# A change to a kernel

A Trainium2 kernel in raw Bass. Each change is traced through the code before it is run; then its result is given, and at the end why.

## The inputs

From the reference program:

~~~python
D_MODEL = 1024
BATCH = 1
SEQ = 512
DEPTH = 2
N_MIXERS = 2
RMS_EPS = 1e-6
ROPE_THETA = 10000.0
NEG_INF = -1e30
N_NSA_LAYERS = (DEPTH + 1) // 2
N_MLA_LAYERS = DEPTH // 2
NSA_HEADS = 16
NSA_HEAD_DIM = D_MODEL // NSA_HEADS
NSA_KV_GROUPS = 4
NSA_HEADS_PER_GROUP = NSA_HEADS // NSA_KV_GROUPS
CMP_LEN = 32
CMP_STRIDE = 16
CMP_CHUNKS = CMP_LEN // CMP_STRIDE
CMP_HIDDEN = 128
SEL_LEN = 64
SEL_RATIO = SEL_LEN // CMP_STRIDE
SEL_TOPK = 16
SEL_FORCE = 1e4
WINDOW = 512
NSA_Q_BLOCK = 64
NSA_Q_DIM = NSA_HEADS * NSA_HEAD_DIM
NSA_KV_DIM = NSA_KV_GROUPS * NSA_HEAD_DIM
NSA_IN_DIM = NSA_Q_DIM + 6 * NSA_KV_DIM + 3 * NSA_HEADS
MLA_HEADS = 8
MLA_NOPE_DIM = 128
MLA_ROPE_DIM = 64
MLA_V_DIM = 128
MLA_Q_LORA = 256
MLA_KV_LORA = 256
MLA_IN_DIM = MLA_Q_LORA + MLA_KV_LORA + MLA_ROPE_DIM
ATTN_Q_BLOCK = 128
MOE_GROUPS = 8
MOE_EXPERTS_PER_GROUP = 8
MOE_EXPERTS = MOE_GROUPS * MOE_EXPERTS_PER_GROUP
MOE_TOP_K = 2
MOE_FF = 256
MOE_BLOCK = 128
~~~

The reference program's inputs, by name, type and shape:

~~~text
x: float32 [1, 512, 1024]
norm_mix: float32 [2, 1024]
norm_ffn: float32 [2, 1024]
nsa_w_in: float32 [1, 1024, 2608]
nsa_cmp_pos: float32 [1, 2, 32, 64]
nsa_cmp_w1: float32 [1, 2, 2048, 128]
nsa_cmp_w2: float32 [1, 2, 128, 64]
nsa_q_norm: float32 [1, 64]
nsa_k_norm: float32 [1, 3, 64]
nsa_w_out: float32 [1, 1024, 1024]
mla_w_in: float32 [1, 1024, 576]
mla_q_lat_norm: float32 [1, 256]
mla_kv_lat_norm: float32 [1, 256]
mla_w_uq: float32 [1, 256, 1536]
mla_w_ukv: float32 [1, 256, 2048]
mla_q_nope_norm: float32 [1, 128]
mla_q_rope_norm: float32 [1, 64]
mla_k_nope_norm: float32 [1, 128]
mla_k_rope_norm: float32 [1, 64]
mla_w_out: float32 [1, 1024, 1024]
moe_w_group: float32 [2, 1024, 8]
moe_b_group: float32 [2, 8]
moe_w_expert: float32 [2, 1024, 64]
moe_b_expert: float32 [2, 64]
moe_w_gate: float32 [2, 64, 1024, 256]
moe_w_up: float32 [2, 64, 1024, 256]
moe_w_down: float32 [2, 64, 256, 1024]
~~~

## The kernel

This version passes the check below. Parts that the changes do not touch are left out, as marked.

~~~python
from contextlib import ExitStack
import numpy as np
import concourse.bass as bass
from concourse import mybir
F32 = mybir.dt.float32
I32 = mybir.dt.int32
BF16 = mybir.dt.bfloat16
F16 = mybir.dt.float16
U32 = mybir.dt.uint32
ALU = mybir.AluOpType
ACT = mybir.ActivationFunctionType
AX = mybir.AxisListType.X
P = 128
D = 1024
S = 512
TILES = S // P
KD = D // P
LAYERS = 2
# ... lines 19 to 22 left out
EXPERTS = GROUPS * PER_GROUP
ROUTER = GROUPS + EXPERTS
TOPK = 2
FF = 256
ROWS = S * TOPK
CHUNKS = ROWS // P
BLOCK = 64
DEAL = 4
# ... lines 31 to 41 left out
DH = 64
# ... lines 43 to 57 left out
ROPE = 64
# ... lines 59 to 67 left out
class Chain:
    def __init__(self, engine, semaphore):
        self.engine, self.semaphore, self.count, self.turn = engine, semaphore, 0, None
# ... lines 71 to 78 left out
        self.turn, self.each, self.before = turn, each, self.count
    def leave(self, turns):
        assert self.count - self.before == self.each, (self.count - self.before, self.each)
        self.turn = None
        self.count = self.before + turns * self.each
    def mark(self, instruction):
        self.count = self.count + 1
# ... lines 86 to 88 left out
def build(nc, a, out, stages):
    with ExitStack() as ctx:
        def sb(name, shape, dt=F32):
            return ctx.enter_context(nc.sbuf_tensor("sb_" + name, shape, dt))
        def sem(name):
            return ctx.enter_context(nc.semaphore(name))
        ps = ctx.enter_context(nc.psum_tensor("ps", [P, 8, 512], F32))
# ... lines 96 to 108 left out
        ones, below, col_no = (sorted_rows[:, ROWS * KD + i * P:ROWS * KD + (i + 1) * P] for i in range(3))
# ... lines 110 to 114 left out
        moe_gain = sb("moe_gain", [P, LAYERS, KD])
        x_block = sb("x_block", [P, 2, BLOCK, KD])
# ... lines 117 to 140 left out
        pos = sb("pos", [P, TOPK, TILES])
        pos_u = sb("pos_u", [P, TOPK * TILES], U32)
        wt = sb("wt", [P, TOPK, TILES])
        count = sb("count", [P, 6, EXPERTS])
# ... lines 145 to 149 left out
        row_of = sb("row_of", [P, EXPERTS], U32)
        row_now = sb("row_now", [P, 2], U32)
# ... lines 152 to 155 left out
        def xs_in(c):
            return xsT[:, c * P:(c + 1) * P, :].rearrange("p n k -> p (n k)")
        block_flat = x_block[:, :, :, :].rearrange("p b n k -> p (b n k)")
        pick = block_flat[:, 0:3 * TILES * EXPERTS].rearrange("p (i t e) -> p i t e", i=3, t=TILES)
        place = block_flat[:, 3 * TILES * EXPERTS:4 * TILES * EXPERTS].rearrange("p (t e) -> p t e", t=TILES)
# ... lines 161 to 166 stand in the diff
        token_no = sb("token_no", [P, TOPK, TILES])
        token_of = sb("token_of", [P, CHUNKS], U32)
        kept_end = sb("kept_end", [P, 2])
# ... lines 170 to 172 left out
        x_dram = nc.dram_tensor("kept_rows", (S, D), F32, kind="Internal").ap()
        h_dram = nc.dram_tensor("token_rows", (S, D), F32, kind="Internal").ap()
        ys_dram = nc.dram_tensor("expert_rows", (ROWS, D), F32, kind="Internal").ap()
        scratch = sorted_space
# ... lines 177 to 364 left out
        dve_step = sem("dve_step")
        router_loaded = sem("router_loaded")
        logits_done = sem("logits_done")
        group_shift = sem("group_shift")
        group_exp = sem("group_exp")
        picks_ready = sem("picks_ready")
# ... lines 371 to 383 stand in the diff
        chunk_turned = sem("chunk_turned")
        xsT_act = sem("xsT_act")
        xsT_dve = sem("xsT_dve")
        weights_loaded = [sem(f"weights_loaded{i}") for i in range(SLOTS)]
        down_part_loaded = [sem(f"down_part_loaded{u}") for u in range(PARTED)]
        block_ready = sem("block_ready")
        up_done = sem("up_done")
        silu_done = sem("silu_done")
# ... lines 392 to 400 left out
        ex = [{n: sem(f"extra{l}_{n}") for n in
               ("loaded", "block", "up", "silu", "hid", "turned", "hidT", "down", "y", "written")}
              for l in range(LAYERS)]
        stored = sem("stored")
        PHASES = 2 * LAYERS
        OUT_PARTS = 2 * TILES
        UP_BANKS = (0, 3)
# ... lines 408 to 413 stand in the diff
        KV_AT = (1, 2, 4, 5)
        SPREAD_AT = 3
# ... lines 416 to 421 left out
        NSA_SMALL = 16 * 6
        def squared(n, t):
# ... lines 424 to 429 stand in the diff
            return (4, 6, 5, 7)[t]
        def mla_bank(u):
# ... lines 432 to 453 left out
        def _(sp):
            def moe_loads(l):
# ... lines 456 to 509 left out
                with sp.If(n > 0):
                    sp.wait_ge(down_done, done + SENT)
                    sp.sem_inc(ex[l]["down"], 1)
                    with sp.Fori(0, n) as q:
                        e = sp.value_load(extra_t[0:1, l, 0, bass.ds(q, 1)], min_val=0, max_val=EXPERTS - 1)
                        sp.wait_ge(ex[l]["down"], q + 1)
                        expert_weights(sp, l, e, SHIFT).then_inc(ex[l]["loaded"], 16)
                    sp.wait_ge(ex[l]["down"], n + 1)
                    sp.sem_inc(y_seen, 1)
            mixers = [0]
            def mla_loads():
                sp.wait_ge(down_done, EXPERTS - 4)
                sp.dma_start(w_in, a["mla_w_in"].rearrange("(p k) n -> p k n", k=KD)).then_inc(mla_in_loaded, 16)
                sp.wait_ge(down_done, EXPERTS)
                sp.dma_start(mla_cols[:, :], a["mla_cols"]).then_inc(small_loaded, 16)
# ... lines 525 to 531 stand in the diff
                mixers[0] += 1
                sp.dma_start(mla_w_out, a["mla_w_out"]).then_inc(out_loaded, 16)
            def nsa_loads():
# ... lines 535 to 556 left out
                for part in range(ROWS // S):
                    sp.dma_start(ys_dram[part * S:(part + 1) * S, :], a["x"]).then_inc(rows_filled, 16)
# ... lines 559 to 576 left out
        def _(pool):
# ... lines 578 to 582 left out
            step(pool.affine_select(out=ident[:, :], in_=ones[:, :], compare_op=ALU.is_equal, fill=0.0,
                                    base=0, pattern=[[-1, P]], channel_multiplier=1))
            step(pool.affine_select(out=below[:, :], in_=ones[:, :], compare_op=ALU.is_gt, fill=0.0,
                                    base=0, pattern=[[1, P]], channel_multiplier=-1))
            step(pool.iota(falling[:, :], pattern=[[-1, 8]], base=8, channel_multiplier=0,
                           allow_small_or_imprecise_dtypes=True))
            step(pool.iota(expert_no[:, :], pattern=[[1, EXPERTS]], base=0, channel_multiplier=0,
                           allow_small_or_imprecise_dtypes=True))
            pool.iota(part_no[:, :], pattern=[[0, 1]], base=0, channel_multiplier=1,
                      allow_small_or_imprecise_dtypes=True).then_inc(consts_ready, 1)
            step(pool.iota(code_no[:, :], pattern=[[-1, EXPERTS]], base=GROUPS * PER_GROUP + PER_GROUP, channel_multiplier=0,
                           allow_small_or_imprecise_dtypes=True))
            step(pool.iota(col_no[:, :], pattern=[[1, P]], base=0, channel_multiplier=0,
                           allow_small_or_imprecise_dtypes=True))
            step(pool.iota(chunk_no[:, :], pattern=[[P, CHUNKS]], base=0, channel_multiplier=0,
# ... lines 598 to 603 stand in the diff
            def load_router(l):
                pool.dma_start(w_router[:, :, :], a["moe_w_router"][l]).then_inc(router_loaded, 16)
                pool.dma_start(b_router[:, :], a["moe_b_router"][l:l + 1, :].partition_broadcast(P)).then_inc(router_loaded, 16)
                pool.dma_start(router_gain[:, :], a["router_gain"][l]).then_inc(router_loaded, 16)
            def unit_scales(u):
# ... lines 609 to 613 left out
                pool.tensor_tensor(unit_ms[:, u % 2, :], unit_ms[:, u % 2, :],
                                   minus_half[:, 0:1].to_broadcast([P, SHARE + 2]), ALU.pow).then_inc(u_scales, 1)
            def nsa_scales():
                for u in range(UNITS):
                    unit_scales(u)
                    if u == 0:
                        pool.dma_start(moe_gain[:, :, :], a["moe_gain"]).then_inc(moe_gain_loaded, 16)
                        pool.dma_start(block_place[:, :], a["block_place"]).then_inc(moe_gain_loaded, 16)
# ... lines 622 to 625 left out
            def latent_scales(t):
# ... lines 627 to 630 left out
                pool.tensor_tensor(c_ms[:, :, t], c_ms[:, :, t], minus_half[:, 0:1].to_broadcast([P, 3]),
                                   ALU.pow).then_inc(c_scales, 1)
            def mla_scales():
                latent_scales(TILES - 1)
                for u in range(MLA_UNITS):
# ... lines 636 to 645 stand in the diff
                pool.wait_ge(tables_ready, l + 1)
                for j in range(2):
                    pool.dma_start(extra_t[0:1, l, j, :], extra_i[0:MAX_EXTRA, j:j + 1]).then_inc(extra_made, 16)
                if l + 1 < LAYERS and 3 in stages:
                    load_router(l + 1)
                if l == 0:
                    pool.wait_ge(rows_filled, 16 * (ROWS // S))
                with pool.Fori(0, SENT_PAIRS) as i:
                    for u in range(2):
                        pool.wait_ge(y_ready, i * 2 + (l * SENT + u + 1))
                        pool.sem_inc(y_seen, 1)
                        pool.indirect_dma_start(
                            out=ys_dram.rearrange("r (j n) -> (r j) n", j=2),
                            out_offset=bass.IndirectOffsetOnAxis(ap=row_now[:, u:u + 1], axis=0),
                            in_=y_sb[:, u, :], in_offset=None, bounds_check=2 * ROWS - 1, oob_is_err=False
# ... lines 661 to 665 left out
                pool.wait_ge(block_ready, base + EXPERTS)
                for t in range(TILES):
                    for k in range(TOPK):
                        c = k * TILES + t
                        pool.indirect_dma_start(
                            out=y_at(l + 1, c), out_offset=None, in_=ys_dram,
                            in_offset=bass.IndirectOffsetOnAxis(ap=pos_u[:, c:c + 1], axis=0),
                            bounds_check=ROWS - 1, oob_is_err=False
                        ).then_inc(rows_landed[c], 16)
# ... lines 675 to 700 left out
        def _(act):
            norms = [0]
            turns = [0]
            def turned_half(m, t):
                bank = 2 * (t % 2) if m in FFN_TURNS else kept_bank(t)
                act.wait_ge(h_turned, 2 * (TILES * m + t) + 1)
                nc.scalar.copy(hT_of[(m + 1) // 2][:, 0:4, t * P:(t + 1) * P],
                               ps[:, bank, :].rearrange("p (k n) -> p k n", k=4)).then_inc(hT_act, 1)
            def norm_squares(layer=None, between=None):
# ... lines 710 to 736 left out
                if layer is not None:
                    def send(t):
                        act.wait_ge(rstd_ready, n * TILES + t + 1)
                        act.wait_ge(x_kept, 16 * (TILES * layer + t + 1))
                        act.wait_ge(h_turned, 2 * (TILES * m + t) + 2)
                        nc.scalar.activation(x[:, t, :], x[:, t, :], ACT.Copy, scale=rstd[:, t:t + 1]).then_inc(h_ready, 1)
                        act.wait_ge(h_ready, TILES * layer + t + 1)
                        act.dma_start(h_dram[t * P:(t + 1) * P, :], x[:, t, :]).then_inc(
# ... lines 745 to 757 left out
            def moe_act(l):
# ... lines 759 to 763 left out
                base = l * EXPERTS
                def gate(done, u):
                    act.wait_ge(up_done, done + 1)
                    nc.scalar.activation(silu[:, :], ps[:, UP_BANKS[u], 0:P], ACT.Silu).then_inc(silu_done, 1)
                def turn_hidden(done):
# ... lines 769 to 789 stand in the diff
                        gate(done, u)
                        turn_hidden(done)
                n = act.value_load(extra_n[0:1, l:l + 1], min_val=0, max_val=MAX_EXTRA)
                s = ex[l]
                with act.If(n > 0):
# ... lines 795 to 797 left out
                    with act.Fori(0, n) as q:
                        row = act.value_load(extra_t[0:1, l, 1, bass.ds(q, 1)], min_val=0, max_val=ROWS - BLOCK)
# ... lines 800 to 804 left out
                        for j in range(2):
                            act.dma_start(ys_dram[bass.ds(row, BLOCK), j * 512:(j + 1) * 512],
                                          y_sb[j * BLOCK:(j + 1) * BLOCK, 0, :]).then_inc(s["written"], 16)
# ... lines 808 to 814 left out
                act.wait_ge(block_ready, base + EXPERTS)
# ... lines 816 to 818 left out
            def mla_act():
# ... lines 820 to 824 left out
                def latent_squares(t):
# ... lines 826 to 828 left out
                    for j, (lo, hi) in enumerate(((0, LORA), (LORA, 2 * LORA), (2 * LORA, MLA_IN))):
                        bank = ps[:, kept_bank(t), lo:hi] if j < 2 else ps[:, kept_bank(t) + 1, 0:ROPE]
# ... lines 831 to 842 left out
                def unit_rows(u):
                    pair, t = u // TILES, u % TILES
                    bank = mla_bank(u)
# ... lines 846 to 897 left out
            def nsa_act():
# ... lines 899 to 917 left out
                def unit_columns(u, part):
                    g, t = u // TILES, u % TILES
                    bank = turn_banks(u)[part]
                    if part == 0:
                        act.wait_ge(u_turned, u + 1)
                        nc.scalar.copy(qk_T[:, g, :, t * P:(t + 1) * P],
                                       ps[:, bank, :].rearrange("p (b n) -> p b n", b=4)).then_inc(qk_taken, 1)
# ... lines 925 to 928 left out
                    nc.scalar.copy(qn_T[:, g % 2, :, t * P:(t + 1) * P],
                                   ps[:, bank, 0:2 * P].rearrange("p (b n) -> p b n", b=2)).then_inc(qn_taken, 1)
                def gelu():
                    act.wait_ge(cmp_products, 1)
                    nc.scalar.copy(cmp_bias[:, :].unsqueeze(2), ps[:, 6:8, KV_GROUPS * N_CMP:KV_GROUPS * N_CMP + 1]).then_inc(cmp_values, 1)
# ... lines 934 to 1004 left out
        def _(pe):
# ... lines 1006 to 1030 left out
            def turn_sums(l, n, t, half):
                x = x_of[l]
                pe.wait_ge(out_added, l * OUT_PARTS + 2 * t + half + 1)
                if t >= 2:
                    pe.wait_ge(hT_dve if half else hT_act, n * TILES + t - 1)
# ... lines 1036 to 1039 left out
            def logits(l, n, t, half):
# ... lines 1041 to 1045 left out
                pe.wait_ge(hT_dve if half else hT_act, n * TILES + t + 1)
# ... lines 1047 to 1049 left out
                if half == 1:
                    last.then_inc(logits_done, 1)
            def count_tile(l, t):
                pe.wait_ge(picks_ready, l * TILES + t + 1)
                nc.tensor.matmul(ps[:, 6, t * EXPERTS:(t + 1) * EXPERTS], below[:, :], pick[:, 2, t, :],
                                 start=(t == 0), stop=(t == 0))
                later = TILES - t
                last = nc.tensor.matmul(ps[:, 6, (t + 1) * EXPERTS:(TILES + 1) * EXPERTS].rearrange("p (t e) -> p t e", t=later),
                                        ones[:, :], pick[:, 2, t:t + 1, :].to_broadcast([P, later, EXPERTS]),
                                        start=(t == 0), stop=(t == TILES - 1))
                last.then_inc(counted, 1)
            def keep_busy(n):
                for _ in range(n):
# ... lines 1063 to 1074 stand in the diff
                def up(n, c, turn):
                    u = c % SLOTS
                    pe.wait_ge(block_ready, n + (base + 1))
                    pe.wait_ge(weights_loaded[u], (turn + (loads(u) + (PARTS[u] - 1) * (l + 1) + 1)) * 16)
                    expert(slot(l, u), x_block[:, c % 2], UP_BANKS[c % 2]).then_inc(up_done, 1)
                def turn_hidden(n):
                    pe.wait_ge(hid_done, n + (base + 1))
                    nc.tensor.transpose(ps[:, 1, 0:P], hid[:, :], ident[:, :]).then_inc(hid_turned, 1)
                def finish(n, c):
                    pe.wait_ge(hidT_ready, n + (base + 1))
                    if c % SLOTS < PARTED and c >= SLOTS:
                        pe.wait_ge(down_part_loaded[c % SLOTS], 16 * (l + 1))
                    expert_down(slot(l, c % SLOTS)).then_inc(down_done, 1)
                def down(n, c):
# ... lines 1089 to 1119 stand in the diff
                with pe.Fori(0, turns) as i:
                    for c in range(FIRST, FIRST + turn):
                        up(i * turn + (c + 1), c + 1, i * 2 + (c + 1) // SLOTS)
                        down(i * turn + c, c)
                for n in range(FIRST + turns * turn, SENT - 2):
                    up(n + 1, n + 1, (n + 1) // SLOTS)
                    down(n, n)
                n = SENT - 2
                down(n, n)
                up(n + 1, n + 1, (n + 1) // SLOTS)
                down(n + 1, n + 1)
                s = ex[l]
                pe.wait_ge(tables_ready, l + 1)
                n = pe.value_load(extra_n[0:1, l:l + 1], min_val=0, max_val=MAX_EXTRA)
                with pe.If(n > 0):
                    with pe.Fori(0, n) as q:
                        pe.wait_ge(s["block"], q + 1)
                        pe.wait_ge(s["loaded"], q * 16 + 16)
                        expert(slot(l, SHIFT), x_block[:, 0], UP_BANKS[0]).then_inc(s["up"], 1)
# ... lines 1139 to 1142 left out
                        expert_down(slot(l, SHIFT)).then_inc(s["down"], 1)
# ... lines 1144 to 1176 left out
            def project_out(w, layer):
                pe.wait_ge(o_out, PAIRS + layer * MLA_PAIRS)
# ... lines 1179 to 1181 left out
                turn = norms[0]
# ... lines 1183 to 1192 left out
                for t in range(TILES):
                    product(t, 0, range(KD // 2))
                    if t >= 1:
                        turn_sums(layer, turn, t - 1, 1)
                    product(t, 0, range(KD // 2, KD))
                    if t >= 1:
                        logits(layer, turn, t - 1, 0)
                        logits(layer, turn, t - 1, 1)
                    product(t, 1, range(KD // 2))
                    turn_sums(layer, turn, t, 0)
                    product(t, 1, range(KD // 2, KD))
                    if t >= 1:
                        count_tile(layer, t - 1)
                logits(layer, turn, TILES - 1, 0)
                turn_sums(layer, turn, TILES - 1, 1)
# ... lines 1208 to 1214 stand in the diff
                def turn_latents(t):
                    pe.wait_ge(c_ready, t + 1)
                    for j in range(4):
# ... lines 1218 to 1237 left out
                def unit_rows(u, part):
                    pair, t = u // TILES, u % TILES
                    bank = mla_bank(u)
# ... lines 1241 to 1287 left out
                def scores(s):
                    pair, t = s // TILES, s % TILES
                    n, bank = (t + 1) * P, mla_score_bank(s)
# ... lines 1291 to 1344 left out
            def nsa_pe():
# ... lines 1346 to 1389 left out
                def unit_columns(u, part):
                    bank = turn_banks(u)[part]
# ... lines 1392 to 1432 left out
                def cmp_scores(g):
                    bank = cmp_banks(g)[0]
# ... lines 1435 to 1443 left out
                def cmp_turn(g):
                    bank = cmp_banks(g)[1]
# ... lines 1446 to 1471 left out
                def scores(s):
                    pair, kind, t = s // PAIR_STEPS, s // TILES % 2, s % TILES
                    g, c, n, bank = pair // 2, pair % 2, (t + 1) * P, score_bank(s)
# ... lines 1475 to 1500 left out
                def weigh(s):
                    pair, kind, t = s // PAIR_STEPS, s // TILES % 2, s % TILES
                    g, bank = pair // 2, out_bank(pair)
# ... lines 1504 to 1546 left out
        def _(dve):
# ... lines 1548 to 1550 left out
            def turned_half(m, t):
                bank = 2 * (t % 2) if m in FFN_TURNS else kept_bank(t)
                dve.wait_ge(h_turned, 2 * (TILES * m + t) + 2)
                nc.vector.tensor_copy(hT_of[(m + 1) // 2][:, 4:8, t * P:(t + 1) * P],
                                      ps[:, bank + 1, :].rearrange("p (k n) -> p k n", k=4)).then_inc(hT_dve, 1)
# ... lines 1556 to 1560 left out
            def pick_tile(l, t):
# ... lines 1562 to 1574 left out
                step(v.scalar_tensor_tensor(out=masked, in0=falling[:, :].unsqueeze(2).to_broadcast([P, 8, 8]), scalar=best,
                                            in1=le, op0=ALU.is_equal, op1=ALU.mult))
                step(v.tensor_reduce(e_val, masked.rearrange("p g e -> p e g"), AX, ALU.add))
                step(v.max(top8[:, t, :], e_val))
                step.mark(v.scalar_tensor_tensor(out=rank[:, 0], in0=e_val, scalar=top8[:, t, 0:1], in1=falling[:, :],
                                                 op0=ALU.is_equal, op1=ALU.mult))
                step(v.scalar_tensor_tensor(out=rank[:, 1], in0=e_val, scalar=top8[:, t, 1:2], in1=falling[:, :],
                                            op0=ALU.is_equal, op1=ALU.mult))
# ... lines 1583 to 1586 left out
                step(v.scalar_tensor_tensor(out=e_code[:, t, :], in0=best.to_broadcast([P, TOPK]), scalar=float(PER_GROUP),
                                            in1=e_best[:, t, :], op0=ALU.mult, op1=ALU.add))
                step(v.tensor_tensor(pick[:, 0:2, t, :], code_no[:, :].unsqueeze(1).to_broadcast([P, TOPK, EXPERTS]),
                                     e_code[:, t, :].unsqueeze(2).to_broadcast([P, TOPK, EXPERTS]), ALU.is_equal))
# ... lines 1591 to 1608 stand in the diff
                                     pos_high[:, :].unsqueeze(2).to_broadcast([P, TOPK * TILES, CHUNKS]), ALU.is_equal))
                step(v.tensor_tensor(high_hot, high_hot,
                                     token_no[:, :, :].rearrange("p k t -> p (k t)").unsqueeze(2).to_broadcast(
                                         [P, TOPK * TILES, CHUNKS]), ALU.mult))
                v.tensor_tensor(low_hot, col_no[:, :].unsqueeze(1).to_broadcast([P, TOPK * TILES, P]),
                                pos_low[:, :].unsqueeze(2).to_broadcast([P, TOPK * TILES, P]), ALU.is_equal).then_inc(hots_ready, 1)
                step(v.tensor_copy(total, totals))
                step.mark(v.tensor_tensor(shifted, logit[:, :, 0:GROUPS], g_top[:, :].unsqueeze(2).to_broadcast([P, TILES, GROUPS]),
                                          ALU.subtract))
                step.mark(v.tensor_tensor(w_work[:, 0], top8[:, :, 1], top8[:, :, 0], ALU.subtract))
                step.join()
# ... lines 1620 to 1628 stand in the diff
                step(v.memset(blocks, 0.0))
                for j in range(1, S // BLOCK):
                    step(v.scalar_tensor_tensor(out=blocks, in0=total, scalar=float(j * BLOCK), in1=blocks,
                                                op0=ALU.is_gt, op1=ALU.add))
                step(v.tensor_tensor_scan(b_upto, ones[:, 0:EXPERTS], blocks, 0.0, ALU.mult, ALU.add))
                step.mark(v.tensor_copy(extra_n[0:1, l:l + 1], b_upto[0:1, EXPERTS - 1:EXPERTS]))
                step(v.tensor_tensor(b_from, b_upto, blocks, ALU.subtract))
                mine, after, row = placed[:, 0, :], placed[:, 1, :], placed[:, 2, :]
                step(v.tensor_scalar(mine, b_from, part_no[:, 0:1], None, ALU.is_le))
                step(v.tensor_scalar(after, b_upto, part_no[:, 0:1], None, ALU.is_gt))
                step(v.tensor_tensor(mine, mine, after, ALU.mult))
                step(v.scalar_tensor_tensor(out=row, in0=b_from, scalar=float(-BLOCK), in1=start, op0=ALU.mult, op1=ALU.add))
                step(v.tensor_scalar(after, part_no[:, 0:1].to_broadcast([P, EXPERTS]), float(BLOCK), float(BLOCK), ALU.mult, ALU.add))
# ... lines 1642 to 1647 left out
                v.tensor_copy(extra_i[:, :], extra_f[:, 0:2]).then_inc(tables_ready, 1)
# ... lines 1649 to 1655 left out
            def split_rows(l):
                v = nc.vector
                upto, start = count[:, 1], count[:, 2]
# ... lines 1659 to 1676 left out
                v.tensor_copy(pos_u[:, :], kept_in[:, 2]).then_inc(sent_ready, 1)
# ... lines 1678 to 1690 left out
            def mla_tables():
# ... lines 1692 to 1694 left out
                half = ROPE // 2
# ... lines 1696 to 1705 left out
            def moe_dve(l):
                route(l)
                base = l * EXPERTS
                def join_hidden(u):
                    nc.vector.tensor_tensor(hid[:, :], silu[:, :], ps[:, UP_BANKS[u], P:2 * P], ALU.mult).then_inc(hid_done, 1)
                def keep_rows(i, u):
                    dve.wait_ge(down_done, i * 2 + (base + u + 1))
                    if l > 0 or not isinstance(i, int) or i > 0:
                        dve.wait_ge(y_written[u], i * 16 + 16 * SENT_PAIRS * l)
                    nc.vector.tensor_copy(row_now[:, u:u + 1], row_of[:, bass.ds(i * 2 + u, 1)])
                    nc.vector.tensor_copy(y_sb[:, u, :], ps[:, 2, :]).then_inc(y_ready, 1)
                def take_block(where, buffer):
                    rows = xsT[:, 0:BLOCK, :] if isinstance(where, int) else xsT[:, bass.ds(where, BLOCK), :]
                    return nc.vector.tensor_tensor(x_block[:, buffer], rows,
                                                   moe_gain[:, l, :].unsqueeze(1).to_broadcast([P, BLOCK, KD]), ALU.mult)
                def deal_block(where, buffer):
                    rows = xsT[:, 0:BLOCK, :] if isinstance(where, int) else xsT[:, bass.ds(where, BLOCK), :]
                    return nc.vector.tensor_tensor(x_block[:, buffer].rearrange("p (a b) k -> p b a k", b=DEAL),
# ... lines 1724 to 1755 stand in the diff
                keep_rows(0, 1)
                with dve.Fori(1, SENT_PAIRS - 1) as i:
                    for u in range(2):
                        dve.wait_ge(silu_done, i * 2 + (base + u + 1))
                        join_hidden(u)
                        r = dve.value_load(start_i[0:1, l, bass.ds(i * 2 + (u + 2), 1)], min_val=0, max_val=ROWS)
                        deal_block(r, u).then_inc(block_ready, 1)
                        keep_rows(i, u)
                for u in range(2):
                    dve.wait_ge(silu_done, base + SENT - 2 + u + 1)
                    join_hidden(u)
                    r = dve.value_load(start_i[0:1, l, SENT + u:SENT + u + 1], min_val=0, max_val=ROWS)
                    take_block(r, u).then_inc(block_ready, 1)
# ... lines 1769 to 1774 left out
                with dve.If(n > 0):
# ... lines 1776 to 1778 left out
                    dve.wait_ge(block_ready, base + EXPERTS)
                    with dve.Fori(0, n) as q:
# ... lines 1781 to 1784 left out
                        dve.wait_ge(s["down"], q + 2)
                        nc.vector.tensor_copy(y_sb[:, 0, :], ps[:, 2, :]).then_inc(s["y"], 1)
                    r = dve.value_load(start_i[0:1, l, SENT:SENT + 1], min_val=0, max_val=ROWS)
                    take_block(r, 0).then_inc(s["block"], 1)
                def keep_here(u):
                    dve.wait_ge(down_done, base + SENT + u + 1)
# ... lines 1791 to 1794 left out
                dve.wait_ge(silu_done, base + SENT + 1)
                join_hidden(0)
                keep_here(0)
# ... lines 1798 to 1804 stand in the diff
                        step(added)
                    else:
                        added.then_inc(x_ready, 1)
# ... lines 1808 to 1812 left out
                dve.wait_ge(silu_done, base + SENT + 2)
                join_hidden(1)
# ... lines 1815 to 1864 left out
            def mla_dve():
# ... lines 1866 to 1868 left out
                half = ROPE // 2
# ... lines 1870 to 1887 left out
                def rotate_key():
# ... lines 1889 to 1891 left out
                    v.tensor_tensor(kr_rows, rope_a.unsqueeze(2).to_broadcast([P, TILES, 2, ROPE]),
                                    rope_b.unsqueeze(2).to_broadcast([P, TILES, 2, ROPE]), ALU.add).then_inc(keys_made, 1)
# ... lines 1894 to 1900 left out
                def unit_norm(u):
                    bank = mla_bank(u)
# ... lines 1903 to 1958 left out
            def nsa_dve():
# ... lines 1960 to 1988 left out
                half = DH // 2
# ... lines 1990 to 2006 left out
                def unit_norm(u):
# ... lines 2008 to 2013 left out
                    v.tensor_tensor(unit_normed(u).rearrange("p (r d) -> p r d", d=DH),
                                    ps[:, unit_bank(u), 0:NORMED].rearrange("p (r d) -> p r d", d=DH),
                                    unit_ms[:, u % 2, :].unsqueeze(2).to_broadcast([P, heads, DH]), ALU.mult).then_inc(u_normed, 1)
# ... lines 2017 to 2135 left out
def layout(inputs):
    arrays = {}
    for name, value in inputs.items():
# ... lines 2139 to 2153 left out
        elif name == "moe_w_gate":
            down = np.asarray(inputs["moe_w_down"])
# ... lines 2156 to 2218 left out
~~~

## The check

Each version is built for the chip and then run in the instruction-level simulator with its race detector on. The run must end, and the outputs must be finite and agree with the reference within bounds. A version can fail by a data race, a semaphore race, a deadlock, NaN or inf, wrong values, a read of memory that it has not written, or a refusal by the build. The simulator fills memory that was never written with NaN and refuses most reads of bytes that still belong to an earlier tile.

## Change 1, to the kernel above

~~~diff
--- before.py
+++ after.py
@@ -161,6 +161,10 @@
         sorted_space = sorted_rows[:, 0:ROWS * KD]
         low_hot = sorted_space[:, 0:4 * P].bitcast(F16).rearrange("p (c n) -> p c n", c=TOPK * TILES)
         high_hot = sorted_space[:, 8 * P:8 * P + 32].bitcast(F16).rearrange("p (c n) -> p c n", c=TOPK * TILES)
+        pair_hot = sorted_space[:, 16 * P:16 * P + 2 * P].bitcast(F16).rearrange("p (t e n) -> p t e n", t=TILES, e=2)
+        pair_tokens = sorted_space[:, 18 * P:18 * P + TILES].bitcast(F16).rearrange("p (t e) -> p t e", t=TILES)
+        token_left = sb("token_left", [P, TILES])
+        token_pair = sb("token_pair", [P, 1], U32)
         pos_low = sb("pos_low", [P, TOPK * TILES], U32)
         pos_high = sb("pos_high", [P, TOPK * TILES], U32)
         chunk_no = sb("chunk_no", [P, CHUNKS])
@@ -371,13 +375,13 @@
         counted = sem("counted")
         router_scaled = sem("router_scaled")
         logits_taken = sem("logits_taken")
+        pair_made = sem("pair_made")
         hots_ready = sem("hots_ready")
         inverted = sem("inverted")
         first_rows_sent = sem("first_rows_sent")
         last_rows_sent = sem("last_rows_sent")
         x_kept = sem("x_kept")
         moe_gain_loaded = sem("moe_gain_loaded")
-        pos_ready = sem("pos_ready")
         token_ready = sem("token_ready")
         tables_ready = sem("tables_ready")
         rows_landed = [sem(f"rows_landed{i}") for i in range(CHUNKS)]
@@ -408,6 +412,8 @@
         OUT_BANKS = 2
         CHUNK_BANK = 4
         FIRST = 2
+        LAST_CHUNK = CHUNKS - 1
+        BASE = 1000.0
         SENT = EXPERTS - 2
         SENT_PAIRS = SENT // 2
         FFN_TURNS = (0, 2)
@@ -424,6 +430,8 @@
             if n % 2:
                 return n // 2 * (3 * TILES - 1) + TILES + min(2 * t + 2, 2 * TILES - 1)
             return n // 2 * (3 * TILES - 1) + t + 1
+        def landed(c, turn):
+            return 16 * turn if c < LAST_CHUNK else 16 * (turn + (turn + 1) // 2)
         def kept_bank(t):
             return (4, 6, 2, 0)[t]
         def latent_bank(t):
@@ -525,7 +533,7 @@
                 sp.dma_start(mla_turn, a["rope"]).then_inc(small_loaded, 16)
                 sp.dma_start(mla_gain, a["mla_gain"].partition_broadcast(P)).then_inc(small_loaded, 16)
                 for c in range(CHUNKS):
-                    sp.wait_ge(rows_landed[c], 32)
+                    sp.wait_ge(rows_landed[c], landed(c, 2))
                 sp.dma_start(w_uq, a["mla_w_uq"].rearrange("(c p) n -> p c n", p=P)).then_inc(mla_up_loaded, 16)
                 sp.dma_start(w_ukv, a["mla_w_ukv"].rearrange("(c p) n -> p c n", p=P)).then_inc(mla_up_loaded, 16)
                 sp.wait_ge(qk_taken, UNITS + MLA_UNITS)
@@ -598,6 +606,8 @@
                            allow_small_or_imprecise_dtypes=True))
             step(pool.iota(token_no[:, :, :], pattern=[[0, TOPK], [P, TILES]], base=0, channel_multiplier=1,
                            allow_small_or_imprecise_dtypes=True))
+            step(pool.iota(token_left[:, :], pattern=[[-P, TILES]], base=int(BASE), channel_multiplier=-1,
+                           allow_small_or_imprecise_dtypes=True))
             step(pool.memset(tri[:, :], 0.0))
             pool.affine_select(out=tri[:, :], in_=tri[:, :], compare_op=ALU.is_ge, fill=NEG,
                                base=0, pattern=[[-1, P]], channel_multiplier=1).then_inc(consts_ready, 1)
@@ -636,10 +646,17 @@
                     unit_scales(UNITS + u)
             def moe_moves(l):
                 base = l * EXPERTS
-                pool.wait_ge(token_ready, l + 1)
+                pool.wait_ge(token_ready, 2 * l + 1)
                 pool.wait_ge(first_rows_sent, 32 * (l + 1))
                 pool.wait_ge(last_rows_sent, 32 * (l + 1))
+                pool.indirect_dma_start(
+                    out=xs_in(LAST_CHUNK), out_offset=None, in_=h_dram,
+                    in_offset=bass.IndirectOffsetOnAxis(ap=token_pair[:, :], axis=0),
+                    bounds_check=S - 1, oob_is_err=False).then_inc(rows_landed[LAST_CHUNK], 16)
+                pool.wait_ge(token_ready, 2 * l + 2)
                 for c in range(CHUNKS):
+                    if c == LAST_CHUNK:
+                        pool.wait_ge(chunk_turned, l * (CHUNKS + 1) + 1)
                     pool.indirect_dma_start(
                         out=xs_in(c), out_offset=None, in_=h_dram,
                         in_offset=bass.IndirectOffsetOnAxis(ap=token_of[:, c:c + 1], axis=0)).then_inc(rows_landed[c], 16)
@@ -769,21 +786,15 @@
                     act.wait_ge(hid_turned, done + 1)
                     nc.scalar.copy(hidT[:, :], ps[:, 1, 0:P]).then_inc(hidT_ready, 1)
                 def chunk_half(c):
-                    act.wait_ge(chunk_turned, l * CHUNKS + c + 1)
+                    act.wait_ge(chunk_turned, l * (CHUNKS + 1) + c + 2)
                     nc.scalar.copy(xsT[:, c * P:c * P + BLOCK, :].rearrange("p n k -> p (n k)"),
                                    ps[:, CHUNK_BANK + 2 * (c % 2), :]).then_inc(xsT_act, 1)
-                chunk_half(0)
-                chunk_half(1)
                 gate(base, 0)
-                chunk_half(2)
                 turn_hidden(base)
-                chunk_half(3)
-                chunk_half(4)
                 gate(base + 1, 1)
-                chunk_half(5)
+                for c in range(CHUNKS):
+                    chunk_half(c)
                 turn_hidden(base + 1)
-                chunk_half(6)
-                chunk_half(7)
                 with act.Fori(1, SENT_PAIRS) as i:
                     for u in range(2):
                         done = i * 2 + (base + u)
@@ -1063,12 +1074,11 @@
                     nc.tensor.matmul(ps[:, 1, :].rearrange("p (i n) -> p i n", i=4), ident[:, :],
                                      ident[:, :].unsqueeze(1).to_broadcast([P, 4, P]), start=True, stop=True)
             def moe_pe(l):
-                pe.wait_ge(hots_ready, l + 1)
+                pe.wait_ge(hots_ready, 2 * l + 2)
                 for c in range(TOPK * TILES):
                     last = nc.tensor.matmul(ps[:, 0, 0:CHUNKS], low_hot[:, c, :], high_hot[:, c, :],
                                             start=(c == 0), stop=(c == TOPK * TILES - 1))
                 last.then_inc(inverted, 1)
-                keep_busy(6)
                 base = l * EXPERTS
                 def loads(u):
                     return l * len(range(u, EXPERTS, SLOTS))
@@ -1089,31 +1099,30 @@
                     turn_hidden(n)
                     finish(n, c)
                 def turn_chunk(c):
-                    pe.wait_ge(rows_landed[c], 32 * l + 16)
+                    pe.wait_ge(rows_landed[c], landed(c, 2 * l + 1))
+                    if c == 0:
+                        pe.wait_ge(block_ready, base + 2)
                     if c >= 2:
                         pe.wait_ge(xsT_act, l * CHUNKS + c - 1)
                         pe.wait_ge(xsT_dve, l * CHUNKS + c - 1)
+                    turn_rows(c, 2 * (c % 2))
+                def turn_rows(c, bank):
                     for k in range(KD):
                         for half in range(2):
                             part = slice(half * BLOCK, (half + 1) * BLOCK)
                             last = nc.tensor.transpose(
-                                ps[:, CHUNK_BANK + 2 * (c % 2) + half, :].rearrange("p (n k) -> p k n", k=KD)[:, k, :],
+                                ps[:, CHUNK_BANK + bank + half, :].rearrange("p (n k) -> p k n", k=KD)[:, k, :],
                                 xs_in(c)[part].rearrange("p (m k) -> p k m", k=KD)[:, k, :], ident[part, part])
                     last.then_inc(chunk_turned, 1)
-                turn_chunk(0)
-                turn_chunk(1)
+                pe.wait_ge(rows_landed[LAST_CHUNK], 48 * l + 16)
+                turn_rows(LAST_CHUNK, 0)
+                keep_busy(1)
                 up(0, 0, 0)
-                turn_chunk(2)
-                turn_hidden(0)
-                turn_chunk(3)
-                turn_chunk(4)
-                finish(0, 0)
                 up(1, 1, 0)
-                turn_chunk(5)
-                turn_hidden(1)
-                turn_chunk(6)
-                turn_chunk(7)
-                finish(1, 1)
+                down(0, 0)
+                for c in range(CHUNKS):
+                    turn_chunk(c)
+                down(1, 1)
                 up(FIRST, FIRST, 0)
                 turn = 2 * SLOTS
                 turns = (SENT - FIRST) // turn
@@ -1208,7 +1217,13 @@
                 logits(layer, turn, TILES - 1, 1)
                 keep_busy(4)
                 count_tile(layer, TILES - 1)
-                keep_busy(4)
+                pe.wait_ge(hots_ready, 2 * layer + 1)
+                for t in range(TILES):
+                    for e in range(2):
+                        last = nc.tensor.matmul(ps[e * BLOCK:(e + 1) * BLOCK, 0, BLOCK:BLOCK + 1], pair_hot[:, t, e, :],
+                                                pair_tokens[:, t, e:e + 1], start=(t == 0), stop=(t == TILES - 1))
+                last.then_inc(inverted, 1)
+                keep_busy(2)
             mixers = [0]
             def mla_pe():
                 hT = hT_of[1]
@@ -1591,18 +1606,26 @@
                 v.tensor_tensor(pick[:, 2, t, :], pick[:, 0, t, :], pick[:, 1, t, :], ALU.add).then_inc(picks_ready, 1)
             def route(l):
                 v = nc.vector
+                dve.wait_ge(picks_ready, (l + 1) * TILES)
+                v.tensor_tensor(pair_tokens, pick[:, 2, :, 0:2], token_left[:, :].unsqueeze(2).to_broadcast([P, TILES, 2]),
+                                ALU.mult).then_inc(pair_made, 1)
                 dve.wait_ge(counted, (l + 1) * TILES)
+                dve.wait_ge(pair_made, l + 1)
+                v.tensor_tensor(pair_hot, col_no[:, 0:BLOCK].unsqueeze(1).unsqueeze(1).to_broadcast([P, TILES, 2, BLOCK]),
+                                ps[:, 6, 0:TILES * EXPERTS].rearrange("p (t e) -> p t e", t=TILES)[:, :, 0:2].unsqueeze(3).to_broadcast(
+                                    [P, TILES, 2, BLOCK]), ALU.is_equal).then_inc(hots_ready, 1)
                 total, upto, start, blocks, b_upto, b_from = (count[:, i] for i in range(6))
                 totals = ps[:, 6, TILES * EXPERTS:(TILES + 1) * EXPERTS]
                 step(v.tensor_tensor_scan(upto, ones[:, 0:EXPERTS], totals, 0.0, ALU.mult, ALU.add))
                 step(v.tensor_tensor(start, upto, totals, ALU.subtract))
+                dve.wait_ge(inverted, 2 * l + 1)
+                v.tensor_scalar(token_pair[:, :], ps[:, 0, BLOCK:BLOCK + 1], -1.0, BASE, ALU.mult, ALU.add).then_inc(token_ready, 1)
                 step(v.tensor_tensor(place[:, :, :], ps[:, 6, 0:TILES * EXPERTS].rearrange("p (t e) -> p t e", t=TILES),
                                      start.unsqueeze(1).to_broadcast([P, TILES, EXPERTS]), ALU.add))
                 step(v.tensor_tensor(placed8.rearrange("p (k t) e -> p k t e", k=TOPK), pick[:, 0:TOPK],
                                      place.unsqueeze(1).to_broadcast([P, TOPK, TILES, EXPERTS]), ALU.mult))
                 step(v.tensor_reduce(pos[:, :, :].rearrange("p k t -> p (k t)"), placed8, AX, ALU.add))
-                v.tensor_copy(pos_u[:, :], pos[:, :, :].rearrange("p k t -> p (k t)")).then_inc(pos_ready, 1)
-                dve.wait_ge(pos_ready, l + 1)
+                step(v.tensor_copy(pos_u[:, :], pos[:, :, :].rearrange("p k t -> p (k t)")))
                 step.mark(v.tensor_scalar(pos_high[:, :], pos_u[:, :], ROWS - P, None, ALU.bitwise_and))
                 step(v.tensor_scalar(pos_low[:, :], pos_u[:, :], P - 1, None, ALU.bitwise_and))
                 step(v.tensor_tensor(high_hot, chunk_no[:, :].unsqueeze(1).to_broadcast([P, TOPK * TILES, CHUNKS]),
@@ -1620,9 +1643,11 @@
                 v.engine_nop().then_inc(group_shift, 1)
                 step.mark(v.memset(start_i[0:1, l, EXPERTS:EXPERTS + 2], 0))
                 step.mark(v.tensor_copy(start_i[0:1, l, 0:EXPERTS], start[0:1, :]))
-                dve.wait_ge(inverted, l + 1)
+                dve.wait_ge(inverted, 2 * l + 2)
                 v.tensor_copy(token_of[:, :], ps[:, 0, 0:CHUNKS]).then_inc(token_ready, 1)
-                dve.wait_ge(moe_gain_loaded, 32)
+            def block_tables(l):
+                v = nc.vector
+                total, upto, start, blocks, b_upto, b_from = (count[:, i] for i in range(6))
                 step(v.tensor_scalar(placed[:, 0, :], total, block_token, float(4 * ROWS), ALU.is_le, ALU.mult))
                 step(v.scalar_tensor_tensor(out=placed[:, 1, :], in0=start, scalar=2.0, in1=placed[:, 0, :], op0=ALU.mult, op1=ALU.add))
                 step.mark(v.tensor_scalar(row_of[:, :], placed[:, 1, :], block_half, None, ALU.add))
@@ -1724,32 +1749,30 @@
                                                    rows.rearrange("p (b a) k -> p b a k", b=DEAL),
                                                    moe_gain[:, l, :].unsqueeze(1).unsqueeze(1).to_broadcast([P, DEAL, BLOCK // DEAL, KD]),
                                                    ALU.mult)
-                dve.wait_ge(tables_ready, l + 1)
                 def chunk_half(c):
-                    dve.wait_ge(chunk_turned, l * CHUNKS + c + 1)
+                    dve.wait_ge(chunk_turned, l * (CHUNKS + 1) + c + 2)
                     nc.vector.tensor_copy(xsT[:, c * P + BLOCK:(c + 1) * P, :].rearrange("p n k -> p (n k)"),
                                           ps[:, CHUNK_BANK + 2 * (c % 2) + 1, :]).then_inc(xsT_dve, 1)
                 def first_block(n, chunks):
                     dve.wait_ge(xsT_act, l * CHUNKS + chunks)
                     dve.wait_ge(xsT_dve, l * CHUNKS + chunks)
-                    if n == 0:
-                        deal_block(0, 0).then_inc(block_ready, 1)
-                    else:
-                        r = dve.value_load(start_i[0:1, l, n:n + 1], min_val=0, max_val=ROWS)
-                        deal_block(r, n % 2).then_inc(block_ready, 1)
-                chunk_half(0)
-                first_block(0, 1)
-                chunk_half(1)
+                    r = dve.value_load(start_i[0:1, l, n:n + 1], min_val=0, max_val=ROWS)
+                    deal_block(r, n % 2).then_inc(block_ready, 1)
+                dve.wait_ge(moe_gain_loaded, 32)
+                dve.wait_ge(chunk_turned, l * (CHUNKS + 1) + 1)
+                for u in range(2):
+                    nc.vector.tensor_tensor(x_block[:, u].rearrange("p (a b) k -> p b a k", b=DEAL),
+                                            ps[:, CHUNK_BANK + u, :].rearrange("p (b a k) -> p b a k", b=DEAL, k=KD),
+                                            moe_gain[:, l, :].unsqueeze(1).unsqueeze(1).to_broadcast([P, DEAL, BLOCK // DEAL, KD]),
+                                            ALU.mult).then_inc(block_ready, 1)
+                block_tables(l)
+                dve.wait_ge(tables_ready, l + 1)
                 share_weights(l)
-                dve.wait_ge(silu_done, base + 1)
-                join_hidden(0)
-                for c in range(2, 5):
-                    chunk_half(c)
-                first_block(1, 5)
+                for u in range(2):
+                    dve.wait_ge(silu_done, base + u + 1)
+                    join_hidden(u)
                 keep_rows(0, 0)
-                dve.wait_ge(silu_done, base + 2)
-                join_hidden(1)
-                for c in range(5, CHUNKS):
+                for c in range(CHUNKS):
                     chunk_half(c)
                 first_block(2, CHUNKS)
                 first_block(3, CHUNKS)
@@ -1798,7 +1821,7 @@
                 x = x_of[l + 1]
                 def add_rows(t, k):
                     c = k * TILES + t
-                    dve.wait_ge(rows_landed[c], 32 * l + 32)
+                    dve.wait_ge(rows_landed[c], landed(c, 2 * l + 2))
                     added = nc.vector.scalar_tensor_tensor(out=x[:, t, :], in0=y_at(l + 1, c), scalar=sent_wt[:, c:c + 1],
                                                            in1=x[:, t, :], op0=ALU.mult, op1=ALU.add)
                     if k == 0:
~~~

### Trace

1. Hunks in order.
- Buffers: `pair_hot` and `pair_tokens` (F16 views in `sorted_space`), `token_left`, `token_pair`.
- Semaphores: `pair_made` added, `pos_ready` removed; constants `LAST_CHUNK`, `BASE`; `landed(c, turn)`.
- SP waits on `rows_landed` through `landed`.
- Pool: iota for `token_left`; an early bounded gather into `xs_in(7)`; the wait before the full gather of chunk 7.
- ACT: `chunk_half` moves after `gate(base + 1, 1)`, with a new `chunk_turned` offset.
- PE: `hots_ready` and `inverted` count two per layer; the early `turn_rows(LAST_CHUNK, 0)` uses banks 4 and 5; both `up` calls precede `down(0, 0)`; eight pair matmuls into bank 0, column 64.
- DVE: `route` is extended, `block_tables` split off, first blocks come from PSUM, `keep_rows(0, 0)` moves after both joins, `add_rows` uses `landed`.

2. Space in `sorted_space`, in fp32 words. `low_hot` is 0..511 and `high_hot` 1024..1055. `pair_hot` is 2048..2303, which is 512 halves = 4·2·64. `pair_tokens` is 2304..2307, 8 halves = 4·2. None overlap. Taking `xs_in(7)` as the eighth chunk, it is 7168..8191 and misses all four. Chunk 2 covers the pair tables, but its gather waits for `token_ready` 2l+2, which follows `inverted` 2l+2, and the pair matmuls precede that on PE. Closed.

3. Do the pair tables give the right tokens? `token_left` is 1000 − 128t − p, from 1000 down to 489, exact in fp16. Bank 6 holds each token's rank in the expert: `below` within the tile, plus `ones` from earlier tiles. `pair_hot` also marks tokens that did not pick the expert, but `pair_tokens` multiplies those by zero. At most one nonzero term per output row, so 1000 minus the sum is the token. An absent rank gives 1000. Rank 64 and above matches no column. Values are right.

4. Pair matmul legality. lhsT is [128, 64], rhs [128, 1], output partitions 0..63 or 64..127 of bank 0. Two accumulation groups are interleaved in one bank: does the second start clear the first? The Trainium skill's PSUM page states that a start clears the bank over the 32-partition quadrants written. Here those are quadrants 0-1 and 2-3, so the groups are independent. The SBUF operands are F16 and output is PSUM; `tensor_scalar` reads one PSUM tensor into SBUF. The `pair_hot` comparison has three free dimensions and one PSUM input. Legal.

5. Bank 0 ownership. With FFN turns, tile 2 used bank 0; with `kept_bank`, tile 3 did. `logits` waits `hT_act`/`hT_dve` for those halves before the pair matmuls. DVE reads column 64 after `inverted` 2l+1. PE's next matmul in bank 0 waits `hots_ready` 2l+2, which DVE increments after that read. `up(0)` waits `block_ready` base+1, after the `token_of` read. `keep_busy` writes bank 1 only. No conflict found.

6. Counts. `hots_ready`, `inverted` and `token_ready` each gain two per layer, matched by 2l+1 and 2l+2. `chunk_turned` gains nine: early 9l+1, chunk c at 9l+c+2; chunk 7 gives 9 and then 18.
For `rows_landed[7]` the increments are early 16, full 32, combine 48; layer 1: 64, 80, 96. `landed(7, 1..4)` = 32, 48, 80, 96, and the early wait 48l+16 = 16, 64. The full gather waits on `chunk_turned`, so PE's wait at 16 cannot be met by a mixture. Other chunks: 16, 32, 48, 64. All agree.

7. Can `x_block` be overwritten too early? `pick` is 768 words and `place` 256, together the whole 1024-word `x_block`. PE's reads of `pick` end before `counted`. `pair_tokens` and `placed8` read it on DVE under `pair_made` and `step`. The two PSUM multiplies come after. The printed part of `block_tables` uses `total`, `start`, `blocks` and `placed`; the placement of `placed` is not printed.

8. First blocks. `turn_rows(7, 0)` fills banks 4 and 5 with halves of 64 tokens by 8. The new "(b a k)" view with b=4 maps token 16b+a exactly as `deal_block` does. `moe_gain_loaded` is awaited first. `turn_chunk(0)` reuses banks 4 and 5 after `block_ready` base+2; chunk 1 uses 6 and 7, read by DVE before that. Chunk 2 waits `xsT_act` and `xsT_dve` at 8l+1; chunk 7 waits at 8l+6. Closed.

9. Does the new order deadlock? PE runs up 0, up 1, then waits `hid_done` base+1. DVE joins 0 after `silu_done` base+1 from ACT's first gate. PE transposes, ACT copies `hidT` and gates 1, DVE joins 1, PE finishes 0. DVE's `keep_rows(0, 0)` takes `down_done` base+1, then all three engines do eight chunks, then PE's `down(1, 1)`. No cycle.

10. Single buffers. Does join 1 overwrite `hid` during transpose 0? ACT's second gate follows its wait for `hid_turned` base+1, so no. That gate also writes `silu` after join 0. ACT writes `hidT` again after `hid_turned` base+2, behind `expert_down` of 0 on PE.

11. Bank 2 looks exposed: `hid_done` base+2 now precedes `keep_rows(0, 0)`, formerly the guard before `finish(1, 1)`. Yet PE's `turn_chunk(2)` waits `xsT_dve` 8l+1, incremented by a DVE copy that stands behind the `y_sb` copy on the same strict FIFO. `finish(1, 1)` comes later still. The guard has moved but exists.

12. Index 1000 exceeds `bounds_check=S - 1`, with `oob_is_err=False`; rows are skipped and `xs_in(7)` retains old bytes there. Who wrote them? Earlier scratch uses are left out. The stale rows pass through transposes and per-token matmuls; the printed start of `row_of` adds 4·ROWS where `total` is at most `block_token`, past 2·ROWS − 1, so their results are dropped. Printed lines show no route for them to an output. Whether `placed8` shares those words is also not printed.

13. Same-engine reads: `pos_u` is now ordered by `step` instead of `pos_ready`; `start_i` and `row_of` are used after `tables_ready`. `first_block(2)` overwrites buffer 0 after `silu_done` base+1.

14. The printed lines close every traced ordering. The riskiest new access is the early gather into chunk 7 with skipped rows, closed for outputs by the `row_of` sentinel and for reuse by the `chunk_turned` wait. The forecast is a pass, with residual risk in old bytes and unprinted aliases.

Verdict before the run: it passes the check (chance of passing: 73 in 100).

### Result

The version passed the check.

## Why change 1 passed

A near version failed with a data race:

~~~text
RaceCondition: Single-core race (core 0)
READ(sb_x_block) without proper synchronization with prior op WRITE(sb_x_block) which is DVE instruction #525, but this READ is only synchronized with DVE instructions through #524.
Prior Instruction I-8004 : DVE TensorTensor wait:S[dve_step]>=210 out=[dt.float32@sb_x_block_set+704:[[1024, 128], [1, 64]]] in=[dt.float32@sb_x_block_set+192:[[1024, 128], [1, 64]], dt.float32@sb_x_block_set+448:[[1024, 128], [1, 64]]] op=AluOpType.add  update:S[picks_ready]++1
[cut]
~~~

From that version to this one:

~~~diff
--- before.py
+++ after.py
@@ -1607,4 +1607,5 @@
             def route(l):
                 v = nc.vector
+                dve.wait_ge(picks_ready, (l + 1) * TILES)
                 v.tensor_tensor(pair_tokens, pick[:, 2, :, 0:2], token_left[:, :].unsqueeze(2).to_broadcast([P, TILES, 2]),
                                 ALU.mult).then_inc(pair_made, 1)
~~~

The easiest place to break was the first new instruction of `route`: `v.tensor_tensor(pair_tokens, pick[:, 2, :, 0:2], ...)`. It reads what `pick_tile` has just written on the same engine, ahead of `dve.wait_ge(counted, (l + 1) * TILES)`. The line that keeps it right is `dve.wait_ge(picks_ready, (l + 1) * TILES)`, at 4 and then 8.

The near version lacks only that line. Its message names the writer: a DVE TensorTensor add into `sb_x_block_set+704`, from +192 and +448, updating `picks_ready`. In the `pick` view, 2·256 + 3·64 = 704, so this is `pick[:, 2, t, :]` for t = 3. The reader is cut off. It is likely the `pair_tokens` multiply, ordered with DVE only through #524 when the writer is #525.

Before the change, `route` waited on `counted` first, and PE raised that only after its own `pe.wait_ge(picks_ready, l * TILES + t + 1)`. That protected the later reads of `pick`; the new read stands before it.

The rule comes from the message: the reader needs a wait that covers the writer, or an explicit drain, before it. The Trainium skill's VectorE page agrees that the DRAIN does not make a same-engine read-after-write safe. It measured a [P,1] scalar operand and a tile's tail; this read takes columns 0 and 1 of 64, so staleness on a chip is not run.

The trace in hindsight. The outcome was reached without the deciding line: no step mentions the `picks_ready` wait in `route`. Step 7 comes nearest, but it asks only whether `x_block` is overwritten too early, and for that question it holds at "`pair_tokens` and `placed8` read it on DVE under `pair_made` and `step`". `pair_made` is raised by the `pair_tokens` multiply itself, so it orders that read before the later overwrites but cannot order it after the write of `pick`; `picks_ready` at 4(l + 1) does, and no step asks for that order. Step 14 therefore names the wrong riskiest access. The recounted semaphore values of step 6 hold. Steps 2, 7 and 12 rested partly on left-out aliases. The pass settles for the simulator that the skipped rows of the early gather and the moved bank 2 guard cause no failure.

To carry over. When a new instruction is placed ahead of an existing cross-engine wait and reads what its own VectorE queue just wrote, check that a wait that covers the last writer, or an explicit drain, stands before it.
